# A change to a kernel

A Trainium2 kernel in raw Bass. Each change is traced through the code before it is run; then its result is given, and at the end why.

## The inputs

From the reference program:

~~~python
D_MODEL = 1024
BATCH = 1
SEQ = 512
DEPTH = 1
DEC_BATCH = 8
DEC_SEQ = 4
PAST_LEN = 1024
PAGE_SIZE = 128
GLA_HEADS = 4
GLA_DK = 64
GLA_DV = 128
GLA_GATE_RANK = 16
GLA_TAU = 16.0
GLA_CHUNK = 16
GLA_WIDTH = GLA_HEADS * GLA_DV
NSA_HEADS = 8
NSA_KV_GROUPS = 2
NSA_REP = NSA_HEADS // NSA_KV_GROUPS
NSA_DH = 64
NSA_WIDTH = NSA_HEADS * NSA_DH
KV_WIDTH = NSA_KV_GROUPS * NSA_DH
CMP_STRIDE = 16
CMP_LEN = 2 * CMP_STRIDE
SEL_BLOCK = 64
SEL_PER = SEL_BLOCK // CMP_STRIDE
SEL_TOP_N = 16
WINDOW = 512
Q_BLOCK = 64
D_FF = 2816
CONV_W = 3
RMS_EPS = 1e-6
BIG = 1e30
IN_SIZES = (GLA_HEADS * GLA_DK, GLA_HEADS * GLA_DK, GLA_WIDTH, GLA_GATE_RANK, GLA_WIDTH,
            NSA_WIDTH, KV_WIDTH, KV_WIDTH, KV_WIDTH, KV_WIDTH, KV_WIDTH, KV_WIDTH, 3 * NSA_HEADS)
D_IN = sum(IN_SIZES)
kernel_name = "hymba_gla_nsa_convffn_step"
~~~

The reference program's inputs, by name, type and shape:

~~~text
x_prompt: float32 [1, 512, 1024]
x_sample: float32 [8, 4, 1024]
cache_kv: float32 [1, 80, 128, 4, 2, 64]
cache_win: float32 [1, 8, 512, 2, 2, 64]
state_gla: float32 [1, 8, 4, 64, 128]
state_conv: float32 [1, 8, 2, 2816]
page_table: int32 [8, 8]
c_prompt: float32 [1, 1024]
c_sample: float32 [8, 1024]
norm1: float32 [1, 1024]
norm2: float32 [1, 1024]
w_ada: float32 [1, 1024, 6144]
b_ada: float32 [1, 6144]
w_in: float32 [1, 1024, 2856]
w_gla_a: float32 [1, 16, 256]
b_gla_a: float32 [1, 256]
gla_norm: float32 [1, 512]
q_norm: float32 [1, 64]
kc_norm: float32 [1, 64]
ks_norm: float32 [1, 64]
kw_norm: float32 [1, 64]
w_ck: float32 [1, 32, 64, 64]
w_cv: float32 [1, 32, 64, 64]
nsa_norm: float32 [1, 512]
w_out: float32 [1, 1024, 1024]
w_up: float32 [1, 1024, 2816]
w_gate: float32 [1, 1024, 2816]
conv_w: float32 [1, 3, 2816]
conv_b: float32 [1, 2816]
w_down: float32 [1, 2816, 1024]
~~~

## The kernel

This version passes the check below. Parts that the changes do not touch are left out, as marked.

~~~python
from contextlib import ExitStack
import numpy as np
import concourse.bass as bass
# ... lines 4 to 9 stand in the diff
P = 128
D = 1024
KD = D // P
SEQ = 512
NB = 8
TS = 4
NS = NB * TS
PAIRS = NB // 2
PR = 2 * 8 * TS
TOK = SEQ + NS
HALF = TOK // 2
QT = SEQ // P
TILES = QT + 1
ROWS = [P] * QT + [NS]
PAST = 1024
PAGES = PAST // P
H = 4
# ... lines 27 to 30 left out
G = 2
R = 4
# ... lines 33 to 39 left out
DF = 2816
FT = DF // P
# ... lines 42 to 46 left out
Z_GV, Z_Q, Z_KC, Z_VC, Z_KS, Z_VS, Z_KW, Z_VW, Z_NG = 0, 512, 1024, 1152, 1280, 1408, 1536, 1664, 1792
ZW = Z_NG + 3 * G * R
# ... lines 49 to 52 left out
SLOT = KD * 528
# ... lines 54 to 68 left out
UNITS = projection_units()
EARLY = 14
def constant_columns():
    at, cols = 0, {}
# ... lines 73 to 80 left out
def constants():
# ... lines 82 to 106 left out
    col = np.arange(NS)
# ... lines 108 to 120 left out
class Steps:
    def __init__(self, eng, sem):
        self.eng, self.sem, self.base, self.n, self.i, self.per = eng, sem, 0, 0, None, 0
    def mark(self, ins):
        ins.then_inc(self.sem, 1)
        self.n += 1
    def settle(self):
        at = self.base + self.n
        self.eng.wait_ge(self.sem, at if self.i is None else self.i * self.per + at)
    def link(self, ins):
        self.mark(ins)
        self.settle()
    def enter(self, i, per):
        self.base, self.n, self.i, self.per = self.base + self.n, 0, i, per
    def leave(self, turns):
        assert self.n == self.per, (self.n, self.per)
        self.base, self.n, self.i = self.base + turns * self.per, 0, None
def hybrid_layer(nc, A, out, cst):
    scr_gate = nc.dram_tensor("scr_gate", (2, G * R, TS, 3, PAIRS), F32, kind="Internal").ap()
    scr_o = nc.dram_tensor("scr_o", (NB, G, R, TS, DH), F32, kind="Internal").ap()
    with ExitStack() as ctx:
        def sb(name, shape, dt=F32):
            return ctx.enter_context(nc.sbuf_tensor(name, shape, dt))
        def sem(name):
            return ctx.enter_context(nc.semaphore(name))
        ctx.enter_context(nc.allow_non_contiguous_dma(reason="small gathers of gates and scalars"))
        twin = [ctx.enter_context(nc.psum_tensor(f"bank{n}", [P, 2, 512], F32)) for n in ("01", "23", "47", "56")]
# ... lines 148 to 160 stand in the diff
        conv = sb("conv", [P, FT, 20])
        cT = sb("cT", [P, KD * SEQS])
        sq = sb("sq", [P, TILES, 12])
        gates = sb("gates", [P, TILES, 24])
        qgain = sb("qgain", [P, 1])
# ... lines 166 to 172 stand in the diff
            for s in shape:
                n *= s
            v = room[0:rows, a:a + n]
            if len(shape) == 2:
                return v.rearrange("p (a b) -> p a b", b=shape[1])
            if len(shape) == 3:
                return v.rearrange("p (a b c) -> p a b c", b=shape[1], c=shape[2])
            return v
# ... lines 181 to 190 left out
        zf = z[:, :, :].rearrange("p a b -> p (a b)")
# ... lines 192 to 236 left out
        pc, pg, pb = [at(10688 + 64 * n, NCS, rows=PR) for n in range(3)]
        pb = pb[:, 0:14]
        peq = at(10832, 14, rows=PR)
        drop = at(10848, NSEL, rows=PR)
        dsm = at(10864, 20, rows=PR)
# ... lines 242 to 252 stand in the diff
        cols_t, cols_ok, cexp_ok, csil_ok, cT_t, cT_ok, conv_t, conv_ok = map(
            sem, ("cols_t", "cols_ok", "cexp_ok", "csil_ok", "cT_t", "cT_ok", "conv_t", "conv_ok"))
        ada_out, ada_row, ada_t, mod_ok = map(sem, ("ada_out", "ada_row", "ada_t", "mod_ok"))
        ssq_ok, rstd_ok, xn_ok, xn_t, feat_ok = map(sem, ("ssq_ok", "rstd_ok", "xn_ok", "xn_t", "feat_ok"))
        unit_out, unit_act, unit_dve, samp_out, samp_ok = map(
            sem, ("unit_out", "unit_act", "unit_dve", "samp_out", "samp_ok"))
        qsq_ok, qss_ok, qrs_ok, qn_ok, q_t, qT_ok, k_t, kT_ok, kv_ok = map(
            sem, ("qsq_ok", "qss_ok", "qrs_ok", "qn_ok", "q_t", "qT_ok", "k_t", "kT_ok", "kv_ok"))
        gexp_ok, gate_ok = map(sem, ("gexp_ok", "gate_ok"))
        la_out, la_ok, lal_ok, lag_ok, b_out, b_ok, dl_ok, ex_ok, glaq_ok = map(
            sem, ("la_out", "la_ok", "lal_ok", "lag_ok", "b_out", "b_ok", "dl_ok", "ex_ok", "glaq_ok"))
        dec_ok, keyc_ok, att_out, att_ok, o_out, o_ok = map(
            sem, ("dec_ok", "keyc_ok", "att_out", "att_ok", "o_out", "o_ok"))
        ld_s0, vm_ok, sg_out, sg_ok = map(sem, ("ld_s0", "vm_ok", "sg_out", "sg_ok"))
        gla_over, bd_zero, ld_wc = map(sem, ("gla_over", "bd_zero", "ld_wc"))
        st = sem("st")
        st_gla, st_gate = sem("st_gla"), sem("st_gate")
        cmp_pe, cmp_dve, cmp_act = map(sem, ("cmp_pe", "cmp_dve", "cmp_act"))
        cs_out, cs_ok, ce_ok, cp_ok, cpt_out, cpt_ok, co_out, co_ok = map(
            sem, ("cs_out", "cs_ok", "ce_ok", "cp_ok", "cpt_out", "cpt_ok", "co_out", "co_ok"))
        qcur_ok, s_out, s_ok, e_ok, t_out, t_ok, pv_out, pv_ok = map(
            sem, ("qcur_ok", "s_out", "s_ok", "e_ok", "t_out", "t_ok", "pv_out", "pv_ok"))
        ld_k, ld_kw, v_free, passed = [sem("ld_k0"), sem("ld_k1")], sem("ld_kw"), sem("v_free"), sem("passed")
        ld_v, dt_out, dt_act, dq_ok, dn_ok = map(sem, ("ld_v", "dt_out", "dt_act", "dq_ok", "dn_ok"))
        da_pe, da_dve, da_act = map(sem, ("da_pe", "da_dve", "da_act"))
# ... lines 278 to 284 stand in the diff
        ut_t, ut_ok = sem("ut_t"), sem("ut_ok")
        dve_steps, act_steps, pool_steps = sem("dve_steps"), sem("act_steps"), sem("pool_steps")
        GD = 16
        ATT = [(g, br, t) for g in range(G) for br in range(2) for t in range(QT)]
        DONE = []
# ... lines 290 to 306 left out
        def unit_home(unit):
            kind, _, (name, j), _, width = unit
            if kind == "t":
                return z[0:ROWS[j], j, name:name + width]
            return {"gqk": gqk[:, j, 0:SEQ], "ga": gaT[:, 0:SEQ], "gr": gr[:, j, 0:SEQ]}[name]
        def piece_home(s, w):
            if w == 6:
                return dTw[:, s, :]
# ... lines 315 to 328 stand in the diff
            for name, first, n in (("norm1", 0, 8), ("norm2", 8, 8), ("b_ada", 16, 48), ("gla_norm", 66, 4)):
                sp.dma_start(rows[first:first + n, :],
                             A[name].rearrange("l (k p) -> (l k) p", p=P)).then_inc(ld_rows, 16)
            for name, row in (("kc_norm", 64), ("q_norm", 65)):
                for g in range(G):
                    sp.dma_start(rows[row:row + 1, g * DH:(g + 1) * DH], A[name]).then_inc(ld_rows, 16)
            nsa_rows = A["nsa_norm"].rearrange("l (g r d) -> (l r) g d", g=G, r=R)
            for g in range(G):
                sp.dma_start(rows[70:74, g * DH:(g + 1) * DH], nsa_rows[:, g, :]).then_inc(ld_rows, 16)
            w_ada = A["w_ada"].rearrange("l (k p) n -> (l p) k n", p=P)
            w_in = A["w_in"].rearrange("l (k p) n -> (l p) k n", p=P)
            for n, item in enumerate(STREAM):
# ... lines 341 to 346 left out
                if n == 6:
                    sp.wait_ge(xn_ok, TILES)
                    sp.dma_start(s0, A["state_gla"].rearrange("l b (p hh) d e -> (l hh d) b p e", p=2)).then_inc(ld_s0, 16)
                if n == 1:
                    sp.dma_start(x[:, 0:QT, :],
                                 A["x_prompt"].rearrange("b (t p) d -> (b p) t d", p=P)).then_inc(ld_x, 16)
                    sp.dma_start(x[0:NS, QT, :],
                                 A["x_sample"].rearrange("b t d -> (b t) d")).then_inc(ld_x, 16)
                if n == 3:
                    sp.dma_start(frows[0:16, :],
                                 A["state_conv"].rearrange("l b k f -> (l b k) f")).then_inc(ld_frows, 16)
                    sp.dma_start(frows[16:19, :], A["conv_w"][0]).then_inc(ld_frows, 16)
                    sp.dma_start(frows[19:20, :], A["conv_b"]).then_inc(ld_frows, 16)
                    sp.dma_start(wga[:, :], A["w_gla_a"][0]).then_inc(ld_small, 16)
                    sp.dma_start(bga[:, :], A["b_gla_a"]).then_inc(ld_small, 16)
                    for j, name in enumerate(("ks_norm", "kw_norm")):
                        sp.dma_start(kgain[:, j, :], A[name][0].partition_broadcast(P)).then_inc(ld_small, 16)
                    sp.dma_start(table[:, :],
                                 A["page_table"].rearrange("b n -> (b n)").unsqueeze(0)).then_inc(ld_small, 16)
# ... lines 366 to 368 left out
            for kv, name in enumerate(("w_ck", "w_cv")):
                for g in range(G):
                    sp.dma_start(wc[g * DH:(g + 1) * DH, kv, :, g * DH:(g + 1) * DH],
                                 A[name][0].rearrange("j d e -> d j e")).then_inc(ld_wc, 16)
# ... lines 373 to 375 left out
            sp.sem_inc(dt_out, 7)
# ... lines 377 to 381 left out
            def load_keys(i):
                for s in range(2):
                    for n, page in enumerate(page_numbers(i, s)):
                        if n % 4 == 0:
                            primed(sp, dt_out, i * 14 + (7 * s + 3 * (n // 4 + 1)))
                        sp.dma_start(kpage[:, n, :],
                                     cache[bass.ds(page, 1), :, 0:384].rearrange("a p c -> (a p) c")).then_inc(ld_k[n // 4], 16)
# ... lines 389 to 391 left out
            def load_values(i):
                for s in range(2):
# ... lines 394 to 396 left out
                    for n, page in enumerate(pages):
                        sp.dma_start(vpage[:, s, n * P:(n + 1) * P],
                                     cache[bass.ds(page, 1), :, 384:512].rearrange("a p c -> (a p) c")).then_inc(ld_v, 16)
                    sp.dma_start(vwin[:, s, :].rearrange("p (t c) -> p t c", c=P),
                                 window[bass.ds(i * 2 + s, 1)].rearrange(
# ... lines 402 to 404 left out
            with sp.Fori(0, PAIRS - 1) as i:
                load_keys(i + 1)
                load_values(i + 1)
            w_out = A["w_out"][0]
            sp.wait_ge(da_pe, 8 * (PAIRS - 1) + 3)
# ... lines 410 to 420 stand in the diff
                    for g in range(G):
# ... lines 422 to 443 stand in the diff
            sp.wait_ge(st_o, GD + 16 * 2 * NB)
            for s in (ld_cond, ld_const, ld_consts):
                sp.wait_ge(s, 16)
        @block.gpsimd
        def _(pool):
            kv_p, kv_s, win_p, win_s = out[2], out[3], out[4], out[5]
            pool.dma_start(win_s[0, :, 0:WIN - TS].rearrange("b k a g d -> b (k a g d)"),
                           A["cache_win"][0, :, TS:WIN].rearrange("b k a g d -> b (k a g d)")).then_inc(st, 16)
            pool.wait_ge(ld_consts, 16)
            pool.wait_ge(o_ok, 2 * QT)
            for b in range(NB // 2):
                pool.tensor_scalar(vm[0][:, b, :], z[0:NS, QT, 0:H * DV], const("seqmask", NS)[:, b:b + 1], None,
# ... lines 456 to 473 left out
            pool.dma_start(kv_p[0, 0].rearrange("(t p) a g d -> p t (a g d)", p=P),
                           z[:, 0:QT, Z_KC:Z_KW]).then_inc(st, 16)
            pool.dma_start(kv_s[0].rearrange("b t a g d -> (b t) (a g d)"), z[0:NS, QT, Z_KC:Z_KW]).then_inc(st, 16)
            pool.dma_start(win_p[0, 0].rearrange("(t p) a g d -> p t (a g d)", p=P),
                           z[:, 0:QT, Z_KW:Z_NG]).then_inc(st, 16)
            for b in range(NB):
                pool.dma_start(win_s[0, b, WIN - TS:WIN].rearrange("t a g d -> t (a g d)"),
                               z[b * TS:(b + 1) * TS, QT, Z_KW:Z_NG]).then_inc(st, 16)
            pool.wait_ge(st_gate, 16 * NB)
            pool.wait_ge(st_gla, 32)
            pool.dma_start(gdec, scr_gate.rearrange("s h t j n -> (s h t) j n")).then_inc(st_o, 16)
            with pool.Fori(0, PAIRS) as i:
                primed(pool, da_dve, i * 10 + 10)
                for s in range(2):
                    for g in range(G):
# ... lines 489 to 504 stand in the diff
                return pe.transpose(dst, src, ident[0:n, 0:n])
            pe.wait_ge(ld_const, 16)
            pe.wait_ge(ld_rows, 16 * 10)
            flip(bank[0][:, 0:74], rows, 74).then_inc(cols_t, 1)
            pe.wait_ge(csil_ok, 1)
            flip(bank[1][:, 0:KD * SEQS], cexp, KD * SEQS).then_inc(cT_t, 1)
            def norm_transposes(turn):
                pe.wait_ge(xn_ok, TILES * (turn + 1))
                for k in range(KD):
                    if k >= 4:
                        pe.wait_ge(feat_ok, 10 * turn + k - 3)
# ... lines 516 to 539 left out
            def unit_product(u):
                kind, n, dst, c0, width = UNITS[u]
# ... lines 542 to 576 left out
            pe.wait_ge(feat_ok, 10)
# ... lines 578 to 585 left out
            for t in range(TILES):
                dst = bank[4 + t // 2][0:ROWS[t], (t % 2) * 256:(t % 2 + 1) * 256]
# ... lines 588 to 606 left out
            for step in range(2 * QT):
# ... lines 608 to 625 left out
                for hh in range(2):
                    part, head = slice(hh * DK, (hh + 1) * DK), 2 * p + hh
                    v = z[:, t, head * DV:(head + 1) * DV]
                    dst = bank[6 + hh][:, 0:P]
# ... lines 630 to 663 left out
            for half in range(2):
                pe.wait_ge(vm_ok, NB // 2 * (half + 1))
# ... lines 666 to 679 left out
            pe.wait_ge(qn_ok, TILES)
# ... lines 681 to 737 left out
            with pe.Fori(0, R) as i:
                def scores(u):
                    g, br, t = ATT[u]
                    primed(pe, s_ok, i * 16 + max(u - 3, 0))
                    pe.matmul(bank[u % 4][:, 0:(t + 1) * P], qcur[g * DH:(g + 1) * DH, t * P:(t + 1) * P],
                              kT[g * DH:(g + 1) * DH, 2 + br, 0:(t + 1) * P], start=True, stop=True).then_inc(s_out, 1)
# ... lines 744 to 772 left out
            def piece(i, v):
# ... lines 774 to 780 left out
                for q in range(4):
                    src = kwin[:, q, :] if w == 6 else kpage[:, (w // 3) * 4 + q, (w % 3) * P:(w % 3 + 1) * P]
                    last = flip(bank[v % 2][:, q * P:(q + 1) * P], src)
                last.then_inc(dt_out, 1)
            def sample_turn(i, following):
# ... lines 786 to 793 left out
                pe.sem_inc(passed, 1)
# ... lines 795 to 811 left out
                pe.sem_inc(passed, 1)
# ... lines 813 to 816 left out
                pe.sem_inc(passed, 1)
# ... lines 818 to 822 left out
                pe.matmul(bank[4][0:PR, 96:128], q, kT[:, 3, SEQ:TOK], start=True, stop=True).then_inc(da_pe, 1)
                pieces(2, 4)
                primed(pe, da_dve, i * 10 + 7)
                pe.sem_inc(passed, 1)
# ... lines 827 to 829 left out
                pe.sem_inc(passed, 1)
# ... lines 831 to 837 left out
                pe.sem_inc(passed, 1)
# ... lines 839 to 857 left out
            for k in range(KD):
                if k >= 7:
                    pe.wait_ge(mx_ok, k - 6)
                for t in range(QT):
                    last = flip(bank[k % 7][:, t * P:(t + 1) * P], z[:, t, k * P:(k + 1) * P])
                last.then_inc(mx_t, 1)
            pe.wait_ge(mx_dve, 2)
# ... lines 865 to 903 stand in the diff
            pe.wait_ge(gel_ok, FT)
            for f in range(FT):
                last = flip(bank[f // 4][0:18, (f % 4) * P:(f % 4 + 1) * P], utail[:, f, :])
# ... lines 907 to 913 stand in the diff
            steps = Steps(a, act_steps)
            def root(dst, src, scale):
                steps.link(a.activation(dst, src, ACT.Ln, bias=eps[0:src.shape[0]], scale=scale))
                return a.activation(dst, dst, ACT.Exp, scale=-0.5)
            a.wait_ge(ld_cond, 32)
            a.activation(cexp, cond, ACT.Exp, scale=-1.0).then_inc(cexp_ok, 1)
            a.wait_ge(ld_const, 16)
            def norm_roots(turn):
                for t in range(TILES):
                    m = ROWS[t]
                    steps.link(a.activation(junk[0:m], x[0:m, t, :], ACT.Square, accum_out=nss[0:m, t:t + 1]))
                root(nss[:, :], nss[:, :], 1.0 / D).then_inc(rstd_ok, 1)
# ... lines 926 to 928 left out
            def unit_out_of_bank(n):
                home = unit_home(UNITS[n])
                a.wait_ge(unit_out, n + 1)
                a.activation(home, unit_bank(n)[0:home.shape[0], 0:home.shape[-1]], ACT.Copy).then_inc(unit_act, 1)
# ... lines 933 to 978 left out
            a.wait_ge(qss_ok, TILES)
            root(sq[:, :, :], sq[:, :, :], 1.0 / DH).then_inc(qrs_ok, 1)
            a.activation(gates[:, 0:QT, :], z[:, 0:QT, Z_NG:ZW], ACT.Exp, scale=-1.0)
            a.activation(gates[0:NS, QT, :], z[0:NS, QT, Z_NG:ZW], ACT.Exp, scale=-1.0).then_inc(gexp_ok, 1)
            for r in range(R):
                a.wait_ge(q_t, r + 1)
                a.activation(qT[:, r, 0:SEQ], bank[4 + r][:, :], ACT.Copy, scale=qgain[:, 0:1]).then_inc(qT_ok, 1)
# ... lines 986 to 988 left out
            a.activation(silu, gr[:, :, :], ACT.Exp, scale=-1.0).then_inc(mx_act, 1)
# ... lines 990 to 997 left out
            a.wait_ge(gs_ok, TILES)
            root(gss[:, :, 0:H], gss[:, :, 0:H], 1.0 / DV).then_inc(mx_act, 1)
# ... lines 1000 to 1005 left out
            with a.Fori(0, R) as i:
# ... lines 1007 to 1013 left out
                for u in range(16):
# ... lines 1015 to 1019 left out
                    a.activation(pt[u % 2][:, 0:n], bank[4 + u % 2][:, 0:n], ACT.Copy).then_inc(t_ok, 1)
            primed(a, pv_ok, 64)
            def piece(i, v):
                primed(a, dt_out, i * 14 + (v + 8))
                a.activation(piece_home(v // 7, v % 7), bank[v % 2][:, :], ACT.Copy).then_inc(dt_act, 1)
# ... lines 1025 to 1047 left out
            for t in range(QT):
                steps.link(a.activation(at(4608, 512), z[:, t, 512:1024], ACT.Square, accum_out=gss[:, t, H:H + 1]))
            root(gss[:, 0:QT, H], gss[:, 0:QT, H], 1.0 / (G * R * DH)).then_inc(mx_act, 1)
            a.wait_ge(st_o, GD + 16 * 2 * NB)
            for b in range(NB):
                for g in range(G):
                    a.dma_start(z[b * TS:(b + 1) * TS, QT, Z_Q:Z_Q + 512].rearrange(
                        "t (r g d) -> t r g d", g=G, d=DH)[:, :, g, :],
                        scr_o[b, g].rearrange("r t d -> t r d")).then_inc(ld_o, 16)
            a.wait_ge(ld_o, 16 * 2 * NB)
# ... lines 1058 to 1066 stand in the diff
                    n = i * 2 + s
# ... lines 1068 to 1074 stand in the diff
                    a.activation(utail[:, bass.ds(n, 1), 0:2].rearrange("p a c -> p (a c)"), up[:, SEQ - 2:SEQ], ACT.Copy)
                    a.activation(cv[:, s, :], up, ACT.Identity, bias=taps[:, 19:20],
                                 scale=taps[:, 18:19]).then_inc(cv_ok, 1)
                    steps.settle()
                    a.activation(utail[:, bass.ds(n, 1), 2:18].rearrange("p a (b c) -> p (a b) c", c=2),
                                 inp[:, :, 4:6], ACT.Copy)
# ... lines 1081 to 1086 stand in the diff
            link = steps.link
            v.memset(nss[:, :], 1.0)
            v.memset(gss[:, :, :], 1.0)
            v.memset(sq[:, :, :], 1.0).then_inc(init_ok, 1)
            v.wait_ge(ld_cond, 32)
# ... lines 1092 to 1101 left out
            def norm_rows(turn):
                v.wait_ge(rstd_ok, turn + 1)
# ... lines 1104 to 1106 left out
            def norm(turn):
                first = 3 * KD * turn
                v.wait_ge(mod_ok, 4 if turn == 0 else 12)
# ... lines 1110 to 1112 left out
                for k in range(KD):
                    v.wait_ge(xn_t, 9 * turn + k + 1)
                    v.tensor_scalar(feat[:, k, 0:SEQ], bank[k % 4][:, :], gain[:, k, 0:1], mod[:, first + k, 0:1],
                                    ALU.mult, ALU.add).then_inc(feat_ok, 1)
                v.wait_ge(xn_t, 9 * turn + 9)
                src = bank[6][:, 0:KD * NS].rearrange("p (k b t) -> p k b t", k=KD, t=TS)
                dst = per_seq(feat[:, :, SEQ:TOK])
                v.tensor_tensor(dst, src, spread(gain[:, :, 1:SEQS], TS), ALU.mult).then_inc(feat_ok, 1)
                v.wait_ge(feat_ok, 10 * turn + 9)
                v.tensor_tensor(dst, dst, spread(mod[:, first:first + KD, 1:SEQS], TS), ALU.add).then_inc(feat_ok, 1)
# ... lines 1123 to 1142 left out
            v.tensor_copy(conv[:, :, :], bank[7][:, 0:FT * 20].rearrange("p (f c) -> p f c", c=20)).then_inc(conv_ok, 1)
# ... lines 1144 to 1160 left out
            for j, (m, tiles) in enumerate(((P, slice(0, QT)), (NS, slice(QT, TILES)))):
                v.wait_ge(lal_ok, j + 1)
                v.scalar_tensor_tensor(out=la[0:m, tiles, :], in0=la[0:m, tiles, :], scalar=0.0, in1=lt[0:m, tiles, :],
                                       op0=ALU.min, op1=ALU.subtract).then_inc(lag_ok, 1)
# ... lines 1165 to 1181 left out
            v.tensor_tensor(efac, bT[:, :, P - 1:SEQ:P], ref[:, :, :, NCH - 1], ALU.subtract).then_inc(dl_ok, 1)
# ... lines 1183 to 1190 left out
            v.tensor_tensor(kds, kds, gqk[:, 2:4, SEQ:TOK], ALU.mult).then_inc(glaq_ok, 1)
# ... lines 1192 to 1240 left out
            v.wait_ge(vm_ok, NB)
            v.tensor_copy(z[0:NS, QT, 0:H * DV], bank[6][0:NS, :]).then_inc(sg_ok, 1)
            for half in range(2):
                v.wait_ge(sg_out, 4 + half)
# ... lines 1245 to 1256 left out
            for t in range(TILES):
                m = ROWS[t]
                src = z[0:m, t, Z_Q:Z_KC].rearrange("p (g r d) -> p g r d", g=G, r=R)
                dst = qn[0:m, t, :].rearrange("p (r g d) -> p g r d", g=G, r=R)
                rs = sq[0:m, t, 0:8].rearrange("p (g r) -> p g r", g=G)
                v.tensor_tensor(dst, src, spread(rs, DH), ALU.mult).then_inc(qn_ok, 1)
# ... lines 1263 to 1285 left out
            for j in range(4):
                v.wait_ge(k_t, j + 1)
                v.tensor_copy(kT[:, j, 0:SEQ], bank[4 + j][:, :]).then_inc(kT_ok, 1)
            v.wait_ge(k_t, 5)
            v.tensor_copy(kT[:, 2:4, SEQ:TOK], bank[1][:, 0:2 * NS].rearrange("p (j n) -> p j n", j=2)).then_inc(kT_ok, 1)
# ... lines 1291 to 1303 left out
            v.wait_ge(mx_act, TILES + 2)
# ... lines 1305 to 1324 left out
            for t in range(QT):
# ... lines 1326 to 1337 left out
                v.tensor_tensor(s, spread(mn, 32), s, ALU.subtract).then_inc(cs_ok, 1)
# ... lines 1339 to 1350 left out
            with v.Fori(0, R) as i:
# ... lines 1352 to 1360 left out
                def biased(u):
# ... lines 1362 to 1365 left out
                    v.sem_inc(passed, 1)
# ... lines 1367 to 1394 left out
            def sample_turn(i, following):
# ... lines 1396 to 1411 left out
                v.sem_inc(passed, 1)
# ... lines 1413 to 1460 left out
            v.wait_ge(mx_act, TILES + 3)
# ... lines 1462 to 1464 left out
            for k in range(KD):
                v.wait_ge(mx_t, k + 1)
                if k < H:
                    v.tensor_tensor(feat[:, k, 0:SEQ], bank[k % 7][:, :], gr[:, k, 0:SEQ], ALU.mult).then_inc(mx_ok, 1)
                else:
                    v.tensor_scalar(feat[:, k, 0:SEQ], bank[k % 7][:, :], cols[:, 66 + k:67 + k], None, ALU.mult).then_inc(mx_ok, 1)
            v.wait_ge(mx_act, TILES + 4)
            v.tensor_scalar(z[0:NS, QT, 512:1024], z[0:NS, QT, 512:1024], gss[0:NS, QT, H:H + 1], None,
                            ALU.mult).then_inc(mx_dve, 1)
            v.wait_ge(mx_t, KD + 1)
            tail = bank[7][:, 0:KD * NS].rearrange("p (k n) -> p k n", k=KD)
            v.tensor_tensor(feat[:, 0:H, SEQ:TOK], tail[:, 0:H, :], gr[:, :, SEQ:TOK], ALU.mult).then_inc(mx_ok, 1)
            v.tensor_tensor(feat[:, H:KD, SEQ:TOK], tail[:, H:KD, :], spread(cols[:, 66 + H:66 + KD], NS),
                            ALU.mult).then_inc(mx_ok, 1)
            def residual(first):
                gate = (2 + 3 * first) * KD
# ... lines 1481 to 1487 stand in the diff
                            primed(v, yt_out, i * 2 + KD * first)
                        m = mod[:, bass.ds(i * 2 + (gate + s), 1), :].rearrange("p a c -> p (a c)")
                        v.tensor_scalar(yT[:, s, 0:SEQ], span[s][:, 0:SEQ], m[:, 0:1], None, ALU.mult).then_inc(y_ok[s], 1)
                        v.tensor_tensor(per_seq(yT[:, s, SEQ:TOK]), per_seq(span[s][:, SEQ:TOK]),
                                        spread(m[:, 1:SEQS], TS), ALU.mult).then_inc(y_ok[s], 1)
                        primed(v, yt_out, n + 1)
                        col = bass.ds(i * 2 * P + s * P, P)
                        xp = x[:, 0:QT, col]
                        v.tensor_tensor(xp, bank[4 + s][:, :].rearrange("p (t c) -> p t c", t=QT), xp,
                                        ALU.add).then_inc(res_ok[s], 1)
# ... lines 1498 to 1507 stand in the diff
                    n = i * 2 + s
                    up = span[2 * s]
                    taps = conv[:, bass.ds(n, 1), :].rearrange("p a c -> p (a c)")
                    inp = cin[:, s, :].rearrange("p (b c) -> p b c", c=6)
                    c, cs_ = cv[:, s, 0:SEQ], per_seq(cv[:, s, SEQ:TOK])
                    v.wait_ge(cv_ok, n + 1)
                    steps.mark(v.scalar_tensor_tensor(out=c[:, 1:SEQ], in0=up[:, 0:SEQ - 1], scalar=taps[:, 17:18],
                                                      in1=c[:, 1:SEQ], op0=ALU.mult, op1=ALU.add))
                    steps.mark(v.scalar_tensor_tensor(out=cs_, in0=inp[:, :, 1:5], scalar=taps[:, 17:18], in1=cs_,
                                                      op0=ALU.mult, op1=ALU.add))
                    steps.settle()
# ... lines 1519 to 1521 left out
                                           op0=ALU.mult, op1=ALU.add).then_inc(cvd_ok, 1)
                    v.wait_ge(gel_ok, n + 1)
                    a_ = act[:, bass.ds(n, 1), :].rearrange("p a c -> p (a c)")
                    v.tensor_tensor(a_, span[2 * s + 1], cv[:, s, :], ALU.mult).then_inc(a_ok[s], 1)
                steps.leave(FT // 2)
            for b in range(6):
# ... lines 1528 to 1533 stand in the diff
        'kc_norm', 'ks_norm', 'kw_norm', 'w_ck', 'w_cv', 'nsa_norm', 'w_out', 'w_up', 'w_gate', 'conv_w',
        'conv_b', 'w_down']
_OUTS = [(1, SEQ, D), (NB, TS, D), (1, 1, SEQ, 4, G, DH), (1, NB, TS, 4, G, DH), (1, 1, WIN, 2, G, DH),
         (1, NB, WIN, 2, G, DH), (1, 1, H, DK, DV), (1, NB, H, DK, DV), (1, 1, 2, DF), (1, NB, 2, DF)]
def kernel(**inputs):
# ... lines 1539 to 1552 left out
~~~

## The check

Each version is built for the chip and then run in the instruction-level simulator with its race detector on. The run must end, and the outputs must be finite and agree with the reference within bounds. A version can fail by a data race, a semaphore race, a deadlock, NaN or inf, wrong values, a read of memory that it has not written, or a refusal by the build. The simulator fills memory that was never written with NaN and refuses most reads of bytes that still belong to an earlier tile.

## Change 1, to the kernel above

~~~diff
--- before.py
+++ after.py
@@ -4,6 +4,7 @@
 from concourse import mybir
 F32 = mybir.dt.float32
 I32 = mybir.dt.int32
+F32R = mybir.dt.float32r
 ALU = mybir.AluOpType
 ACT = mybir.ActivationFunctionType
 AX = mybir.AxisListType
@@ -148,13 +149,21 @@
         bank = [twin[n][:, h, :] for n, h in ((0, 0), (0, 1), (1, 0), (1, 1), (2, 0), (3, 0), (3, 1), (2, 1))]
         wide = twin[3]
         span = [b[:, :, :].rearrange("p h n -> p (h n)")[:, 512 - HALF:512 - HALF + TOK] for b in twin]
+        shapes = {
+            "feat": [P, KD, TOK],
+            "ring": [P, 2, SLOT],
+            "z": [P, TILES, ZW],
+            "gr": [P, H, TOK],
+            "qk": [P, R + 4, TOK],
+            "room": [P, 14000 + TILES * D],
+        }
+        with ExitStack() as scope:
+            feat, ring, z, gr, qk, room = [scope.enter_context(nc.sbuf_tensor(n, sh, F32)) for n, sh in shapes.items()]
+        same_place = {n: sb(n + "_r", sh, F32R) for n, sh in shapes.items()}
+        qT, kT = qk[:, 0:R, :], qk[:, R:R + 4, :]
+        def rounded(ap):
+            return bass.AP(tensor=same_place[ap.tensor.name], offset=ap.offset, ap=ap.ap)
         cs = sb("cs", [P, CW])
-        feat = sb("feat", [P, KD, TOK])
-        ring = sb("ring", [P, 2, SLOT])
-        z = sb("z", [P, TILES, ZW])
-        gr = sb("gr", [P, H, TOK])
-        qT = sb("qT", [P, R, TOK])
-        kT = sb("kT", [P, 4, TOK])
         mod = sb("mod", [P, 6 * KD, SEQS])
         gain = sb("gain", [P, KD, SEQS])
         cols = sb("cols", [P, 74])
@@ -166,7 +175,6 @@
         nss = sb("nss", [P, TILES])
         gss = sb("gss", [P, TILES, H + 1])
         table = sb("table", [1, NB * PAGES], I32)
-        room = sb("room", [P, 14000 + TILES * D])
         x = room[:, 14000:14000 + TILES * D].rearrange("p (t d) -> p t d", d=D)
         def at(a, *shape, rows=P):
             n = 1
@@ -242,11 +250,19 @@
         dacc = at(10888, PAIRS * P, rows=PR)
         gdec = at(13464, 3, PAIRS, rows=PR)
         act = at(0, FT, TOK)
-        cin = at(11968, 2, NB * 6)
-        yT = at(12900, 2, TOK)
-        cv = zf[:, 0:2 * TOK].rearrange("p (a b) -> p a b", a=2)
-        utail = zf[:, 1088:1088 + FT * 18].rearrange("p (f c) -> p f c", c=18)
-        ustage = zf[0:18, 2048:2048 + DF]
+        yT, cv = [zf[:, n * TOK:(n + 2) * TOK].rearrange("p (a b) -> p a b", a=2) for n in (0, 2)]
+        utail = zf[:, 2176:2176 + FT * 18].rearrange("p (f c) -> p f c", c=18)
+        cin = zf[:, 2576:2576 + 2 * NB * 6].rearrange("p (a b) -> p a b", a=2)
+        ustage = zf[0:18, 2672:2672 + DF]
+        def act_high(k):
+            return feat[:, k, :] if k < KD else qk[:, k - KD, :] if k < 2 * KD else gr[:, k - 2 * KD, :] \
+                if k < 2 * KD + H else at(FT * TOK, 2, TOK)[:, k - 2 * KD - H, :]
+        rf = ring[:, :, :].rearrange("p a b -> p (a b)")
+        w_raw, w_high, w_low = [[rf[:, (a + s) * KD * P:(a + s + 1) * KD * P] for s in range(2)] for a in (0, 2, 4)]
+        u_raw = [zf[:, 4984 + s * 2 * KD * P:4984 + (s + 1) * 2 * KD * P] for s in range(2)]
+        u_high, u_low = [[ring[:, s, a * KD * P:(a + 2) * KD * P] for s in range(2)] for a in (0, 2)]
+        d_low = [zf[:, 6264:6264 + FT * P], rf[:, FT * P:2 * FT * P]]
+        d_high = [rf[:, 0:FT * P], rf[:, 2 * FT * P:3 * FT * P]]
         ld_cond, ld_rows, ld_const, ld_consts, ld_x, ld_frows, ld_small = map(
             sem, ("ld_cond", "ld_rows", "ld_const", "ld_consts", "ld_x", "ld_frows", "ld_small"))
         ld_place = [sem(f"ld_place{n}") for n in range(4)]
@@ -278,7 +294,11 @@
         st_o, ld_o = map(sem, ("st_o", "ld_o"))
         mx_act, mx_dve, mx_t, mx_ok = map(sem, ("mx_act", "mx_dve", "mx_t", "mx_ok"))
         gs_ok, init_ok = sem("gs_ok"), sem("init_ok")
-        ld_w, ld_u, ld_d = [[sem(f"ld_{n}{k}") for k in range(2)] for n in "wud"]
+        ld_w, ld_u = [[sem(f"ld_{n}{k}") for k in range(2)] for n in "wu"]
+        ld_d = [[sem(f"ld_d{k}{h}") for h in range(2)] for k in range(2)]
+        w_high_ok, w_split, u_split, d_high_ok, d_split = map(
+            sem, ("w_high_ok", "w_split", "u_split", "d_high_ok", "d_split"))
+        fh_ok, fl_ok, ah_ok, al_ok = map(sem, ("fh_ok", "fl_ok", "ah_ok", "al_ok"))
         y_ok, res_ok, a_ok = [[sem(f"{n}_ok{k}") for k in range(2)] for n in ("y", "res", "a")]
         y_out, yt_out = map(sem, ("y_out", "yt_out"))
         u_out, cv_ok, cvd_ok, gel_ok = map(sem, ("u_out", "cv_ok", "cvd_ok", "gel_ok"))
@@ -315,14 +335,17 @@
             half = slice((w // 3) * 512, (w // 3 + 1) * 512)
             return dTs[:, s, half] if w % 3 == 2 else dTc[:, w % 3, s, half]
         PRIMED = [s_ok, t_ok, pv_ok, pv_out, t_out, s_out, dt_out, da_dve, yt_out, v_free,
-                  y_out, u_out, *y_ok, *res_ok, *a_ok]
+                  *y_ok, *res_ok, *a_ok]
+        PRIMED_TWICE = [y_out, u_out, w_split, u_split]
         def primed(eng, s, n):
-            eng.wait_ge(s, n + 1)
+            eng.wait_ge(s, n + (2 if s in PRIMED_TWICE else 1))
         block = ctx.enter_context(nc.Block())
         @block.sync
         def _(sp):
             for s in PRIMED:
                 sp.sem_inc(s, 1)
+            for s in PRIMED_TWICE:
+                sp.sem_inc(s, 2)
             sp.dma_start(cond[0:KD, :], A["c_prompt"].rearrange("s (k p) -> (s k) p", p=P)).then_inc(ld_cond, 16)
             sp.dma_start(cond[KD:SEQS * KD, :], A["c_sample"].rearrange("s (k p) -> (s k) p", p=P)).then_inc(ld_cond, 16)
             sp.dma_start(cs[:, 0:P + 1], cst[:, 0:P + 1]).then_inc(ld_const, 16)
@@ -410,11 +433,10 @@
             primed(sp, v_free, PAIRS)
             sp.dma_start(x[:, 0:QT, :], A["x_prompt"].rearrange("b (t p) d -> (b p) t d", p=P)).then_inc(ld_x, 16)
             sp.dma_start(x[0:NS, QT, :], A["x_sample"].rearrange("b t d -> (b t) d")).then_inc(ld_x, 16)
-            sp.sem_inc(y_out, 1)
             with sp.Fori(0, KD // 2) as i:
                 for s in range(2):
-                    primed(sp, y_out, i * 2 + s)
-                    slot = ring[:, s, 0:KD * P].rearrange("p (k n) -> p k n", k=KD)
+                    primed(sp, w_split, i * 2 + (s - 1))
+                    slot = w_raw[s].rearrange("p (k n) -> p k n", k=KD)
                     col = bass.ds(i * 2 * P + s * P, P)
                     sp.dma_start(slot[:, 0:H, :], w_out[0:H * DV, col].rearrange(
                         "(k p) n -> p k n", p=P)).then_inc(ld_w[s], 16)
@@ -422,22 +444,41 @@
                         sp.dma_start(slot[g * DH:(g + 1) * DH, H:KD, :],
                                      w_out[H * DV + g * R * DH:H * DV + (g + 1) * R * DH, col].rearrange(
                                          "(r d) n -> d r n", d=DH)).then_inc(ld_w[s], 16)
-            primed(sp, y_out, KD + 1)
-            sp.sem_inc(u_out, 1)
+            sp.wait_ge(mx_t, KD + 1)
+            sp.wait_ge(st, 16 * 12)
             w_ug = [A[n][0].rearrange("(k p) n -> p k n", p=P) for n in ("w_up", "w_gate")]
             with sp.Fori(0, FT // 2) as i:
                 for s in range(2):
-                    primed(sp, u_out, i * 2 + s)
+                    primed(sp, u_split, i * 2 + (s - 1))
                     for j in range(2):
-                        sp.dma_start(ring[:, s, j * KD * P:(j + 1) * KD * P].rearrange("p (k n) -> p k n", k=KD),
+                        sp.dma_start(u_raw[s][:, j * KD * P:(j + 1) * KD * P].rearrange("p (k n) -> p k n", k=KD),
                                      w_ug[j][:, :, bass.ds(i * 2 * P + s * P, P)]).then_inc(ld_u[s], 16)
-            w_down = A["w_down"][0].rearrange("(k p) n -> p k n", p=P)
-            primed(sp, u_out, FT + 1)
-            with sp.Fori(0, KD // 2) as i:
-                for s in range(2):
-                    primed(sp, y_out, i * 2 + (KD + s))
-                    sp.dma_start(ring[:, s, 0:FT * P].rearrange("p (k n) -> p k n", k=FT),
-                                 w_down[:, :, bass.ds(i * 2 * P + s * P, P)]).then_inc(ld_d[s], 16)
+            w_down = A["w_down"][0].rearrange("(h k p) n -> h p k n", p=P, h=2)
+            y_p, y_s = out[0].rearrange("b (t p) d -> (b p) t d", p=P), out[1].rearrange("b t d -> (b t) d")
+            def load_down(i, s):
+                for h in range(2):
+                    half = slice(h * FT // 2 * P, (h + 1) * FT // 2 * P)
+                    sp.dma_start(d_low[s][:, half].rearrange("p (k n) -> p k n", k=FT // 2),
+                                 w_down[h][:, :, bass.ds(i * 2 * P + s * P, P)]).then_inc(ld_d[s][h], 16)
+            def store_result(i, s):
+                primed(sp, res_ok[s], i * 2 + (KD + 2))
+                col = bass.ds(i * 2 * P + s * P, P)
+                sp.dma_start(y_p[:, :, col], x[:, 0:QT, col]).then_inc(st, 16)
+                sp.dma_start(y_s[:, col], x[0:NS, QT, col]).then_inc(st, 16)
+            primed(sp, u_split, FT)
+            load_down(0, 0)
+            primed(sp, u_out, FT)
+            load_down(0, 1)
+            sp.wait_ge(ut_ok, 6)
+            sp.dma_start(out[8].rearrange("l b k f -> (l b k) f"), ustage[0:2, :]).then_inc(st, 16)
+            sp.dma_start(out[9].rearrange("l b k f -> (l b k) f"), ustage[2:18, :]).then_inc(st, 16)
+            with sp.Fori(0, KD // 2 - 1) as i:
+                for s in range(2):
+                    primed(sp, y_out, i * 2 + (KD + 1 + s))
+                    load_down(i + 1, s)
+                    store_result(i, s)
+            for s in range(2):
+                store_result(KD // 2 - 1, s)
             sp.wait_ge(st, 16 * 30)
             sp.wait_ge(st_gla, 32)
             sp.wait_ge(st_gate, 16 * NB)
@@ -489,16 +530,32 @@
                         dst = scr_o[bass.ds(i * 2 + s, 1), g].rearrange("b r t d -> (b r t) d")
                         pool.dma_start(dst, dacc[s * NS + g * R * TS:s * NS + (g + 1) * R * TS,
                                                  bass.ds(i * P + g * DH, DH)]).then_inc(st_o, 16)
-            pool.wait_ge(ut_ok, 6)
-            pool.dma_start(out[8].rearrange("l b k f -> (l b k) f"), ustage[0:2, :]).then_inc(st, 16)
-            pool.dma_start(out[9].rearrange("l b k f -> (l b k) f"), ustage[2:18, :]).then_inc(st, 16)
-            y_p, y_s = out[0].rearrange("b (t p) d -> (b p) t d", p=P), out[1].rearrange("b t d -> (b t) d")
+            steps = Steps(pool, pool_steps)
             with pool.Fori(0, KD // 2) as i:
                 for s in range(2):
-                    primed(pool, res_ok[s], i * 2 + (KD + 2))
-                    col = bass.ds(i * 2 * P + s * P, P)
-                    pool.dma_start(y_p[:, :, col], x[:, 0:QT, col]).then_inc(st, 16)
-                    pool.dma_start(y_s[:, col], x[0:NS, QT, col]).then_inc(st, 16)
+                    pool.wait_ge(w_high_ok, i * 2 + (s + 1))
+                    pool.tensor_tensor(rounded(w_low[s]), w_raw[s], w_high[s], ALU.subtract).then_inc(w_split, 1)
+            for k in range(5, KD):
+                pool.wait_ge(fh_ok, 9 + k + 1)
+                pool.tensor_tensor(rounded(feat[:, k, 0:SEQ]), feat[:, k, 0:SEQ], qk[:, k, 0:SEQ],
+                                   ALU.subtract).then_inc(fl_ok, 1)
+            primed(pool, y_out, KD)
+            with pool.Fori(0, FT // 2) as i:
+                steps.enter(i, 2)
+                for s in range(2):
+                    pool.wait_ge(ld_u[s], i * 32 + 32)
+                    primed(pool, u_out, i * 2 + (s - 1))
+                    pool.sem_inc(passed, 1)
+                    steps.link(pool.tensor_copy(rounded(u_high[s]), u_raw[s]))
+                    pool.tensor_tensor(rounded(u_low[s]), u_raw[s], u_high[s], ALU.subtract).then_inc(u_split, 1)
+                steps.leave(FT // 2)
+            with pool.Fori(0, KD // 2) as i:
+                for s in range(2):
+                    for h in range(2):
+                        half = slice(h * FT // 2 * P, (h + 1) * FT // 2 * P)
+                        pool.wait_ge(d_high_ok, i * 4 + (2 * s + h + 1))
+                        pool.tensor_tensor(rounded(d_low[s][:, half]), d_low[s][:, half], d_high[s][:, half],
+                                           ALU.subtract).then_inc(d_split, 1)
         @block.tensor
         def _(pe):
             def flip(dst, src, n=P):
@@ -865,39 +922,50 @@
             for k in range(KD):
                 last = flip(bank[7][:, k * NS:(k + 1) * NS], z[0:NS, QT, k * P:(k + 1) * P], NS)
             last.then_inc(mx_t, 1)
-            def residual_product(ld, tiles, per_load, first):
+            def split_product(dst, high, low, x_high, x_low, first, last):
+                pe.matmul(dst, rounded(high), rounded(x_high), start=first, stop=False)
+                pe.matmul(dst, rounded(high), rounded(x_low), start=False, stop=False)
+                return pe.matmul(dst, rounded(low), rounded(x_high), start=False, stop=last)
+            def residual_product(first):
+                tiles = FT if first else KD
                 with pe.Fori(0, KD // 2) as i:
                     for s in range(2):
-                        pe.wait_ge(ld[s], i * per_load + per_load)
+                        if not first:
+                            primed(pe, w_split, i * 2 + (s + 1))
                         primed(pe, y_ok[s], i * 2 + KD * first)
-                        w = ring[:, s, 0:tiles * P].rearrange("p (k n) -> p k n", k=tiles)
-                        src = feat if tiles == KD else act
+                        high, low = (d_high[s], d_low[s]) if first else (w_high[s], w_low[s])
                         for half in (slice(0, HALF), slice(HALF, TOK)):
                             for k in range(tiles):
-                                last = pe.matmul(span[s][:, half], w[:, k, :], src[:, k, half],
-                                                 start=(k == 0), stop=(k == tiles - 1))
+                                if first and half.start == 0:
+                                    if k % (FT // 2) == 0:
+                                        pe.wait_ge(d_split, i * 4 + (2 * s + k // (FT // 2) + 1))
+                                    pe.wait_ge(al_ok, k + 1)
+                                x_high, x_low = (act_high(k), act[:, k]) if first else (qk[:, k], feat[:, k])
+                                last = split_product(span[s][:, half], high[:, k * P:(k + 1) * P],
+                                                     low[:, k * P:(k + 1) * P], x_high[:, half], x_low[:, half],
+                                                     k == 0, k == tiles - 1)
                         last.then_inc(y_out, 1)
                         primed(pe, y_ok[s], i * 2 + (KD * first + 2))
                         primed(pe, res_ok[s], i * 2 + KD * first)
                         for t in range(QT):
                             flip(bank[4 + s][:, t * P:(t + 1) * P], yT[:, s, t * P:(t + 1) * P])
                         flip(bank[6 + s][0:NS, 0:P], yT[:, s, SEQ:TOK]).then_inc(yt_out, 1)
-            pe.wait_ge(mx_ok, KD + 2)
-            residual_product(ld_w, KD, 48, 0)
+            pe.wait_ge(fl_ok, 9)
+            residual_product(0)
             primed(pe, res_ok[0], KD)
             primed(pe, res_ok[1], KD)
             norm_transposes(1)
-            pe.wait_ge(feat_ok, 20)
+            pe.wait_ge(fl_ok, 18)
             with pe.Fori(0, FT // 2) as i:
                 for s in range(2):
-                    pe.wait_ge(ld_u[s], i * 32 + 32)
+                    primed(pe, u_split, i * 2 + (s + 1))
                     primed(pe, a_ok[s], i)
-                    w = ring[:, s, 0:2 * KD * P].rearrange("p (j k n) -> p j k n", j=2, k=KD)
                     for j in range(2):
                         for half in (slice(0, HALF), slice(HALF, TOK)):
                             for k in range(KD):
-                                last = pe.matmul(span[2 * s + j][:, half], w[:, j, k, :], feat[:, k, half],
-                                                 start=(k == 0), stop=(k == KD - 1))
+                                w = slice((j * KD + k) * P, (j * KD + k + 1) * P)
+                                last = split_product(span[2 * s + j][:, half], u_high[s][:, w], u_low[s][:, w],
+                                                     qk[:, k, half], feat[:, k, half], k == 0, k == KD - 1)
                     last.then_inc(u_out, 1)
             primed(pe, a_ok[0], FT // 2)
             primed(pe, a_ok[1], FT // 2)
@@ -907,7 +975,7 @@
                 if f % 4 == 3 or f == FT - 1:
                     last.then_inc(ut_t, 1)
             pe.wait_ge(ut_ok, 6)
-            residual_product(ld_d, FT, 16, 1)
+            residual_product(1)
         @block.scalar
         def _(act_eng):
             a = act_eng
@@ -1058,9 +1126,23 @@
             steps.link(a.activation(at(4608, 512)[0:NS], z[0:NS, QT, 512:1024], ACT.Square,
                                     accum_out=gss[0:NS, QT, H:H + 1]))
             root(gss[0:NS, QT, H:H + 1], gss[0:NS, QT, H:H + 1], 1.0 / (G * R * DH)).then_inc(mx_act, 1)
+            def rounded_features(turn, ready, n):
+                for k in range(KD):
+                    a.wait_ge(ready, n + k + 1)
+                    a.activation(rounded(qk[:, k, 0:SEQ]), feat[:, k, 0:SEQ], ACT.Copy).then_inc(fh_ok, 1)
+                a.wait_ge(ready, n + KD + 2)
+                a.activation(rounded(qk[:, :, SEQ:TOK]), feat[:, :, SEQ:TOK], ACT.Copy).then_inc(fh_ok, 1)
+            rounded_features(0, mx_ok, 0)
+            with a.Fori(0, KD // 2) as i:
+                for s in range(2):
+                    a.wait_ge(ld_w[s], i * 48 + 48)
+                    primed(a, y_out, i * 2 + (s - 1))
+                    a.sem_inc(passed, 1)
+                    a.activation(rounded(w_high[s]), w_raw[s], ACT.Copy).then_inc(w_high_ok, 1)
             primed(a, res_ok[0], KD)
             primed(a, res_ok[1], KD)
             norm_roots(1)
+            rounded_features(1, feat_ok, 10)
             with a.Fori(0, FT // 2) as i:
                 steps.enter(i, 4)
                 for s in range(2):
@@ -1068,7 +1150,7 @@
                     up = span[2 * s]
                     taps = conv[:, bass.ds(n, 1), :].rearrange("p a c -> p (a c)")
                     inp = cin[:, s, :].rearrange("p (b c) -> p b c", c=6)
-                    primed(a, u_out, n + 2)
+                    primed(a, u_out, n + 1)
                     primed(a, a_ok[s], i)
                     steps.mark(a.activation(inp[:, :, 2:6], per_seq(up[:, SEQ:TOK]), ACT.Copy))
                     steps.mark(a.activation(inp[:, :, 0:2], taps[:, 0:16].rearrange("p (b c) -> p b c", c=2), ACT.Copy))
@@ -1081,6 +1163,23 @@
                     a.wait_ge(cvd_ok, n + 1)
                     a.activation(cv[:, s, :], cv[:, s, :], ACT.Gelu_apprx_tanh).then_inc(gel_ok, 1)
                 steps.leave(FT // 2)
+            primed(a, u_out, FT)
+            primed(a, a_ok[0], FT // 2)
+            primed(a, a_ok[1], FT // 2)
+            def rounded_down(i, s, h):
+                half = slice(h * FT // 2 * P, (h + 1) * FT // 2 * P)
+                a.wait_ge(ld_d[s][h], i * 16 + 16)
+                a.activation(rounded(d_high[s][:, half]), d_low[s][:, half], ACT.Copy).then_inc(d_high_ok, 1)
+            for h in range(2):
+                rounded_down(0, 0, h)
+                for k in range(h * FT // 2, (h + 1) * FT // 2):
+                    a.activation(rounded(act_high(k)), act[:, k, :], ACT.Copy).then_inc(ah_ok, 1)
+            for h in range(2):
+                rounded_down(0, 1, h)
+            with a.Fori(0, KD // 2 - 1) as i:
+                for s in range(2):
+                    for h in range(2):
+                        rounded_down(i + 1, s, h)
         @block.vector
         def _(v):
             steps = Steps(v, dve_steps)
@@ -1481,7 +1580,7 @@
                 with v.Fori(0, KD // 2) as i:
                     for s in range(2):
                         n = i * 2 + (s + KD * first)
-                        primed(v, y_out, n + 2)
+                        primed(v, y_out, n + 1)
                         if s == 0:
                             primed(v, yt_out, i * 2 + KD * first)
                         else:
@@ -1498,10 +1597,20 @@
                         xs = x[0:NS, QT, col]
                         v.tensor_tensor(xs, bank[6 + s][0:NS, 0:P], xs, ALU.add).then_inc(res_ok[s], 1)
             v.wait_ge(ld_x, 64)
+            v.wait_ge(st, 16 * 12)
+            def feature_rest(turn, tiles):
+                for k in range(tiles):
+                    v.wait_ge(fh_ok, 9 * turn + k + 1)
+                    v.tensor_tensor(rounded(feat[:, k, 0:SEQ]), feat[:, k, 0:SEQ], qk[:, k, 0:SEQ],
+                                    ALU.subtract).then_inc(fl_ok, 1)
+                v.wait_ge(fh_ok, 9 * turn + 9)
+                v.tensor_tensor(rounded(feat[:, :, SEQ:TOK]), feat[:, :, SEQ:TOK], qk[:, :, SEQ:TOK],
+                                ALU.subtract).then_inc(fl_ok, 1)
+            feature_rest(0, KD)
             residual(0)
             norm_rows(1)
             norm(1)
-            v.wait_ge(st, 16 * 12)
+            feature_rest(1, 5)
             with v.Fori(0, FT // 2) as i:
                 steps.enter(i, 2 * 2)
                 for s in range(2):
@@ -1528,6 +1637,9 @@
                 v.wait_ge(ut_t, b + 1)
                 n = min(512, DF - b * 512)
                 v.tensor_copy(ustage[:, b * 512:b * 512 + n], bank[b][0:18, 0:n]).then_inc(ut_ok, 1)
+            for k in range(FT):
+                v.wait_ge(ah_ok, k + 1)
+                v.tensor_tensor(rounded(act[:, k, :]), act[:, k, :], act_high(k), ALU.subtract).then_inc(al_ok, 1)
             residual(1)
 _INS = ['x_prompt', 'x_sample', 'cache_kv', 'cache_win', 'state_gla', 'state_conv', 'page_table', 'c_prompt',
         'c_sample', 'norm1', 'norm2', 'w_ada', 'b_ada', 'w_in', 'w_gla_a', 'b_gla_a', 'gla_norm', 'q_norm',
~~~

### Trace

1. Hunks in order.
- `F32R` is added.
- `feat, ring, z, gr, qk, room` are allocated in a scope that closes. F32R twins in `same_place` are then allocated, and `rounded(ap)` rebuilds an AP on the twin. `qT`, `kT` become halves of `qk`.
- `yT, cv, utail, cin, ustage, u_raw, d_low[0]` now lie in `zf`. `w_raw/high/low, u_high/low, d_high, d_low[1]` sit in `ring`. `act_high(k)` lies in `feat`, `qk`, `gr`, `room`.
- New semaphores: `ld_d[s][h]`, `w_high_ok`, `*_split`, `d_high_ok`, `fh_ok`, `fl_ok`, `ah_ok`, `al_ok`. `y_out, u_out, w_split, u_split` are primed by 2.
- SP: loads go to raw buffers; `load_down` and `store_result` are new; output stores move here from Pool.
- Pool: low parts of w, feat, u, d.
- PE: three F32R matmuls per tile.
- ACT: high parts of w, `feat`, d and `act`, with `rounded_down`.
- DVE: `feature_rest`, low parts of `act`.

2. Aliases. The twins have the same shapes, order and element size as the freed tensors, and nothing is allocated between the two sets. They land on the same bytes only if the allocator reuses the freed addresses in order. The Trainium skill does not say, so this stays open. `qk` replaces `qT` plus `kT` at equal size. No DMA writes an F32R destination, so no cast falls on the SP queue. Pool operands are all SBUF.

3. Layout. TOK=544, ZW=1816, `zf` holds 9080 words, `rf` holds 2×4224=8448.
- `zf`: `yT` 0:1088, `cv` 1088:2176, `utail` 2176:2572, `cin` 2576:2672, `ustage` 2672:5488 on partitions 0:18, `u_raw[0]` 4984:7032, `u_raw[1]` 7032:9080, `d_low[0]` 6264:9080.
- `rf`: `w_raw` 0:2048, `w_high` 2048:4096, `w_low` 4096:6144. `u_high[0]` 0:2048, `u_low[0]` 2048:4096, `u_high[1]` 4224:6272, `u_low[1]` 6272:8320. `d_high[0]` 0:2816, `d_low[1]` 2816:5632, `d_high[1]` 5632:8448.
- `act_high(20..21)` is `room` 11968:13056, past `act` (0:11968). All in bounds.

4. Priming. For a twice-primed semaphore, `primed(n)` means n real increments. The old code primed `y_out` by 1 plus one `sem_inc`. DVE's old raw wait was n+3; the new one is (n+1)+2, the same value. ACT's `u_out` wait matches likewise. The waits with `(s - 1)` at i=0, s=0 give raw 1, met at once.

5. w_out phase.
- SP at (i,s) needs `w_split` ≥ 2i+s−1 real. At i=1, s=0 that is 1, so Pool's subtract on `w_raw[0]` is done. That subtract followed ACT's copy through `w_high_ok`.
- ACT waits `ld_w[s]` ≥ 48i+48 (three DMAs) and `y_out` ≥ 2i+s−1 real. So the product that read `w_high[s]` and `w_low[s]` two turns earlier has finished before either is rewritten.
- PE waits `w_split` ≥ 2i+s+1, and `fl_ok` ≥ 9, which comes from 8+1 DVE increments, each behind `fh_ok`.
- ACT overwrites `qT`/`kT` after `mx_ok` ≥ 1, which follows `mx_t`, issued on PE after its attention work. Closed.

6. `yT` now covers `z[:,0,0:1088]`. The Pool store of `kv_p` reads columns 1024 onward of that tile. The moved `v.wait_ge(st, 16 * 12)` precedes `residual(0)`. Twelve DMAs (1+3+8) precede it on `st`, and no later `st` DMA starts before `ut_ok`. PE's flips of `z` finish at `mx_t` = 9, which DVE awaits. Ordered.

7. Second split. `fh_ok` reaches 18. DVE adds 5+1 to `fl_ok` and Pool adds 3 (k=5..7, waits 15..17), giving 18, the full total PE waits for. ACT rewrites `qk` after `res_ok[s]` ≥ KD, which follows all eight products.

8. Up phase.
- SP writes `u_raw` after `mx_t` ≥ 9 and `st` ≥ 192, so the readers of `z` tiles 2..4 are done.
- Pool waits `y_out` ≥ 8 real before overwriting the w buffers, then `ld_u[s]`, then `u_out` ≥ 2i+s−1. The copy is linked before the subtract.
- SP's reload waits `u_split` ≥ 2i+s−1.
- At the last trip, i=10, s=1, PE needs `u_split` 22, which Pool supplies.
- `ustage` overlaps `u_raw[0]` at 4984:5488. DVE writes it after `ut_t`, after PE's wait on `u_split` 22. Closed.

9. Down phase, first loads. `load_down(0,0)` follows `u_split` 22, which frees `u_raw`. `load_down(0,1)` follows `u_out` 22, which frees `rf`. ACT waits `u_out` 22 and both `a_ok` before writing `d_high[0]`, `feat`, `qk`, `gr`. PE waits `al_ok` ≥ k+1 and `d_split` per half. Totals: `d_split` 16, `al_ok` 22.

10. Down phase, reloads. SP waits `y_out` ≥ 2i+9+s real. At i=0, s=0 that is 9, the first down product, which read `d_high[0]` and `d_low[0]`; `load_down(1,0)` follows. `rounded_down(i+1,s,h)` has no wait on `y_out`. Its wait `ld_d[s][h]` ≥ 16(i+1)+16 needs that very DMA, which SP issued after the wait. The write to `d_high[s]` is therefore ordered through the DMA. Each half has its own semaphore with one DMA in flight. Pool's in-place subtract follows `d_high_ok`.

11. Cycle test on SP. `store_result(0,0)` waits `res_ok[0]` raw 11, that is 10 real increments.
- DVE in `residual(1)` at i=0, s=0 needs `y_out` ≥ 9, then `yt_out` ≥ 9 real.
- PE flips after `y_ok[0]` and needs nothing from SP beyond the loads already issued.
- At s=1, PE needs `d_split` 3 and 4 from `load_down(0,1)`, already issued.
- At i=2, s=1 SP needs `y_out` 14, the product (2,1), loaded on the previous trip.
- The tail stores wait raw 3·2+10+1=17, the final value (1+8+8).
No cycle. The `st` count is 12+2+16=30, matching `16 * 30`.

12. Removed waits. Pool's `ut_ok` and `res_ok` waits move to SP with their DMAs. PE's `mx_ok` and `feat_ok` waits are implied through ACT's `ready` waits and `fl_ok`. SP's `primed(sp, y_out, KD + 1)` is replaced by Pool's `primed(pool, y_out, KD)`. SP's `u_out` wait before the down loads remains for s=1.

13. Same-engine neighbours. ACT's copies write disjoint slices and read data behind semaphores. DVE's in-place subtract of `feat` follows its own earlier write through `mx_ok`/`feat_ok` and `fh_ok`. Pool's ops each sit behind a wait on their producer. The new `yT` write follows waits on `yt_out`.

14. Values. high + low rebuilds each operand, and only low×low is dropped, a second-order term. `start` is set only on the first matmul of k=0. Each half of `span` lies in its own bank, because 512−272+272=512. Bytes written under the `_r` name are read under the plain name in the subtracts (`w_high[s]`, `qk`, `act_high(k)`), and in-place ops read one name while writing the other. That is sound by address if step 2 holds. A build check on F32R outputs or on the freed tensors is not decided by the printed lines.

15. Weighing. No race, miscount or cycle follows from the printed lines. The open points are the alias placement and the builder's acceptance of F32R writes; either would show as a refusal or an unwritten read. The riskiest new access is ACT's rewrite of `d_high[s]`. It is closed by `primed(sp, y_out, i * 2 + (KD + 1 + s))` ahead of `load_down(i + 1, s)`, together with `a.wait_ge(ld_d[s][h], i * 16 + 16)`. The forecast is a pass.

Verdict before the run: it passes the check (chance of passing: 57 in 100).

### Result

The version read memory that it had not written, or went out of bounds.

~~~text
RuntimeError: Attempt to read data for sbuf tensor qk (id: 10) accessed memory that's potentially conflicting with
  - qk_r (line 144, 
~~~

## Trying a fix

The message refuses a read of `qk` (id: 10) over bytes that may belong to `qk_r`; line 144, in `qk_r`'s entry, is the `return` of `sb`, and the text is cut there. ACT's `rounded_features(0, mx_ok, 0)` writes `qk` bytes under the name `qk_r`. After `fh_ok`, DVE's `feature_rest(0, KD)` subtracts plain `qk[:, k, 0:SEQ]`: the right address, the wrong owner. Earlier plain reads of plain-written bytes ran, so the last writer's name appears to decide. That subtract set it off; step 14 called such reads sound. A repair must read rounded bytes through the twin. Separate storage would cost space. The same slip stands at the `qk` tail, Pool's `qk`, `w_high`, `u_high`, `d_high`, and DVE's `act_high`.

~~~diff
--- before.py
+++ after.py
@@ -535,8 +535,8 @@
                 for s in range(2):
                     pool.wait_ge(w_high_ok, i * 2 + (s + 1))
-                    pool.tensor_tensor(rounded(w_low[s]), w_raw[s], w_high[s], ALU.subtract).then_inc(w_split, 1)
+                    pool.tensor_tensor(rounded(w_low[s]), w_raw[s], rounded(w_high[s]), ALU.subtract).then_inc(w_split, 1)
             for k in range(5, KD):
                 pool.wait_ge(fh_ok, 9 + k + 1)
-                pool.tensor_tensor(rounded(feat[:, k, 0:SEQ]), feat[:, k, 0:SEQ], qk[:, k, 0:SEQ],
+                pool.tensor_tensor(rounded(feat[:, k, 0:SEQ]), feat[:, k, 0:SEQ], rounded(qk[:, k, 0:SEQ]),
                                    ALU.subtract).then_inc(fl_ok, 1)
             primed(pool, y_out, KD)
@@ -548,5 +548,5 @@
                     pool.sem_inc(passed, 1)
                     steps.link(pool.tensor_copy(rounded(u_high[s]), u_raw[s]))
-                    pool.tensor_tensor(rounded(u_low[s]), u_raw[s], u_high[s], ALU.subtract).then_inc(u_split, 1)
+                    pool.tensor_tensor(rounded(u_low[s]), u_raw[s], rounded(u_high[s]), ALU.subtract).then_inc(u_split, 1)
                 steps.leave(FT // 2)
             with pool.Fori(0, KD // 2) as i:
@@ -555,5 +555,5 @@
                         half = slice(h * FT // 2 * P, (h + 1) * FT // 2 * P)
                         pool.wait_ge(d_high_ok, i * 4 + (2 * s + h + 1))
-                        pool.tensor_tensor(rounded(d_low[s][:, half]), d_low[s][:, half], d_high[s][:, half],
+                        pool.tensor_tensor(rounded(d_low[s][:, half]), d_low[s][:, half], rounded(d_high[s][:, half]),
                                            ALU.subtract).then_inc(d_split, 1)
         @block.tensor
@@ -1602,8 +1602,8 @@
                 for k in range(tiles):
                     v.wait_ge(fh_ok, 9 * turn + k + 1)
-                    v.tensor_tensor(rounded(feat[:, k, 0:SEQ]), feat[:, k, 0:SEQ], qk[:, k, 0:SEQ],
+                    v.tensor_tensor(rounded(feat[:, k, 0:SEQ]), feat[:, k, 0:SEQ], rounded(qk[:, k, 0:SEQ]),
                                     ALU.subtract).then_inc(fl_ok, 1)
                 v.wait_ge(fh_ok, 9 * turn + 9)
-                v.tensor_tensor(rounded(feat[:, :, SEQ:TOK]), feat[:, :, SEQ:TOK], qk[:, :, SEQ:TOK],
+                v.tensor_tensor(rounded(feat[:, :, SEQ:TOK]), feat[:, :, SEQ:TOK], rounded(qk[:, :, SEQ:TOK]),
                                 ALU.subtract).then_inc(fl_ok, 1)
             feature_rest(0, KD)
@@ -1640,5 +1640,5 @@
             for k in range(FT):
                 v.wait_ge(ah_ok, k + 1)
-                v.tensor_tensor(rounded(act[:, k, :]), act[:, k, :], act_high(k), ALU.subtract).then_inc(al_ok, 1)
+                v.tensor_tensor(rounded(act[:, k, :]), act[:, k, :], rounded(act_high(k)), ALU.subtract).then_inc(al_ok, 1)
             residual(1)
 _INS = ['x_prompt', 'x_sample', 'cache_kv', 'cache_win', 'state_gla', 'state_conv', 'page_table', 'c_prompt',
~~~

Every printed read of a high part now names the twin that wrote it, while raw operands keep the plain name their writer used. Addresses, counts and space stay as they were. The new risk is a subtract that mixes an F32 and an F32R input, which the build could refuse. A race or a value fault after the first subtract may also have been hidden. Since F32R holds ordinary four-byte values, a pass is more likely than not. Chance of passing: 71 in 100.

The patched version stopped with an error in the simulator.

~~~text
RuntimeError: Attempt to update semaphore #166 st but it's being used by a software dma
~~~

### A second try, on top of the first

The run shows the first fault gone: the refused `qk` read no longer appears, and a second fault, which it hid, now shows. The message says that semaphore #166, `st`, is updated while a software DMA uses it. Pool's twelve stores count on `st`, and DMAs from Pool are software DGE. Change 1 moved the last eighteen stores to SP, two of `ustage` and 2·8 of `x`, but left their `.then_inc(st, 16)`. SP is hardware DGE. SP has already waited for `st` ≥ 192, so shared ownership, not a pending Pool store, is the likely fault. SP's stores need a hardware-DMA semaphore. `ld_x` serves without allocating another: four SP loads end at 64, and SP's final wait becomes 16·(4 + 18).

~~~diff
--- before.py
+++ after.py
@@ -464,6 +464,6 @@
                 primed(sp, res_ok[s], i * 2 + (KD + 2))
                 col = bass.ds(i * 2 * P + s * P, P)
-                sp.dma_start(y_p[:, :, col], x[:, 0:QT, col]).then_inc(st, 16)
-                sp.dma_start(y_s[:, col], x[0:NS, QT, col]).then_inc(st, 16)
+                sp.dma_start(y_p[:, :, col], x[:, 0:QT, col]).then_inc(ld_x, 16)
+                sp.dma_start(y_s[:, col], x[0:NS, QT, col]).then_inc(ld_x, 16)
             primed(sp, u_split, FT)
             load_down(0, 0)
@@ -471,6 +471,6 @@
             load_down(0, 1)
             sp.wait_ge(ut_ok, 6)
-            sp.dma_start(out[8].rearrange("l b k f -> (l b k) f"), ustage[0:2, :]).then_inc(st, 16)
-            sp.dma_start(out[9].rearrange("l b k f -> (l b k) f"), ustage[2:18, :]).then_inc(st, 16)
+            sp.dma_start(out[8].rearrange("l b k f -> (l b k) f"), ustage[0:2, :]).then_inc(ld_x, 16)
+            sp.dma_start(out[9].rearrange("l b k f -> (l b k) f"), ustage[2:18, :]).then_inc(ld_x, 16)
             with sp.Fori(0, KD // 2 - 1) as i:
                 for s in range(2):
@@ -480,5 +480,5 @@
             for s in range(2):
                 store_result(KD // 2 - 1, s)
-            sp.wait_ge(st, 16 * 30)
+            sp.wait_ge(ld_x, 16 * 22)
             sp.wait_ge(st_gla, 32)
             sp.wait_ge(st_gate, 16 * NB)
~~~

`st` now belongs to Pool's twelve stores alone, which SP and DVE await at 192. The first `ustage` store follows `ut_ok` 6, and DVE reaches that after its `ld_x` wait for 64, so the new increments cannot disturb that wait. The final count is 64 + 288 = 352. The risk is a further fault in the down phase, or a left-out use of `ld_x`; a pass remains the likelier result. Chance of passing: 77 in 100.

The patched version passed the check.

The run confirms the patched version in the simulator; it was not run on a chip. The first patch only changes the name and dtype under which the same bytes are read. The second removes the sharing of `st` and adds no order, but makes `ld_x` count loads and stores. None of the seven renamed reads, nor any single moved increment, was tested alone. The second forecast's doubt about `ld_x` concerned left-out lines.

## Why change 1 failed

The first rule comes from the stated check and the first message, and the pass with the renamed reads fits it: most reads through one tensor of bytes last written through another are refused, even when a semaphore orders them. Before the change each of these bytes had one tensor name in the printed lines.

By the code, the refused read is ordered by `fh_ok` and gets the intended bytes, so there only the checker objects (not run on a chip).

The second rule comes from the second message: a semaphore that software DMAs use may not also be updated by another kind of issuer. By the Trainium skill's page "DMA: Bandwidth & Descriptors", DMAs from GpSimd use software descriptor generation and those from SP use hardware. Before the change all the printed stores on `st` were issued by Pool. SP's wait for `st` at 192 stood before its first store on `st`, and the update was refused all the same. Whether a chip would meet a fault from this sharing was not run.

The trace in hindsight. Step 14 stood on the first fault and closed it: "Bytes written under the `_r` name are read under the plain name in the subtracts (`w_high[s]`, `qk`, `act_high(k)`) ... That is sound by address if step 2 holds." It judged a read by address alone, although the stated check refuses most reads of bytes that still belong to an earlier tile. Its list also omitted `u_high[s]` and `d_high[s][:, half]`, which have the same defect.

Step 15 saw only the other case: it expected a refusal or an unwritten read if the alias placement failed, whereas this refusal arises because the twins overlap. Steps 5 and 7 proved order through `w_high_ok` and `fh_ok`, which settles nothing about ownership.

The second fault was in print too. Step 1 noted that "output stores move here from Pool", and step 11 added up "12+2+16=30" for `st` without asking which engines issue the DMAs. The sum is right; the sharing is the fault. The patched version counts the 18 moved stores on `ld_x`.

To carry over. When a change lays a second tensor over the same SBUF bytes, list for every read the tensor name of the last write to those bytes. Most reads under the other name are refused by the simulator even when a semaphore orders them. When a DMA moves between Pool and a hardware queue (SP or ACT), check also which engines' DMAs share its semaphore, not only the total.
